# A change to a kernel

A Trainium2 kernel in raw Bass. Each change is traced through the code before it is run; then its result is given, and at the end why.

## The inputs

From the reference program:

~~~python
D_MODEL = 1024
BATCH = 1
SEQ = 1024
DEPTH = 1
DEC_BATCH = 8
DEC_SEQ = 1
PAST_LEN = 8192
PAGE_SIZE = 128
HG_DK = 64
HG_DV = 64
HG_HEADS = D_MODEL // 256
HG_KW = HG_HEADS * HG_DK
HG_WIDTH = HG_HEADS * HG_DV
HG_CHUNK = 16
MB_HEADDIM = 64
MB_HEADS = D_MODEL // 128
MB_DINNER = MB_HEADS * MB_HEADDIM
MB_GROUPS = 2
MB_DSTATE = 64
MB_CONV = 4
MB_CONV_DIM = MB_DINNER + 2 * MB_GROUPS * MB_DSTATE
MB_CHUNK = 128
RW_HEAD = 64
RW_HEADS = D_MODEL // 256
RW_WIDTH = RW_HEADS * RW_HEAD
RW_W_LORA = 32
RW_A_LORA = 32
RW_G_LORA = 64
RW_SHIFT_DIM = 3 * RW_WIDTH + RW_W_LORA + RW_A_LORA + RW_G_LORA
RW_GN_EPS = 64e-5
MIX_WIDTH = HG_WIDTH + MB_DINNER + RW_WIDTH
HG_IN = 2 * HG_KW + 2 * HG_WIDTH
MB_IN = MB_DINNER + MB_CONV_DIM + MB_HEADS
IN_DIM = HG_IN + MB_IN + RW_SHIFT_DIM
D_FF = ((8 * D_MODEL // 3 + 255) // 256) * 256
N_MOD = 6
RMS_EPS = 1e-6
kernel_name = "hymba_hgrn2_ssd_rwkv7_adaln_step"
~~~

The reference program's inputs, by name, type and shape:

~~~text
x_prompt: float32 [1, 1024, 1024]
x_sample: float32 [8, 1, 1024]
state_hgrn: float32 [1, 8, 4, 64, 64]
state_ssm: float32 [1, 8, 8, 64, 64]
state_conv: float32 [1, 8, 3, 768]
state_wkv: float32 [1, 8, 4, 64, 64]
state_shift: float32 [1, 8, 896]
c_prompt: float32 [1, 1024]
c_sample: float32 [8, 1024]
w_ada: float32 [1, 1024, 6144]
b_ada: float32 [1, 6144]
g_norm1: float32 [1, 1024]
w_in: float32 [1, 1024, 3208]
hg_lb_logits: float32 [1, 256]
hg_norm_g: float32 [1, 256]
mb_conv_w: float32 [1, 4, 768]
mb_conv_b: float32 [1, 768]
mb_dt_bias: float32 [1, 8]
mb_A_log: float32 [1, 8]
mb_D: float32 [1, 8]
mb_norm_g: float32 [1, 512]
rw_mu: float32 [1, 896]
rw_w0: float32 [1, 256]
rw_w2: float32 [1, 32, 256]
rw_a0: float32 [1, 256]
rw_a2: float32 [1, 32, 256]
rw_g2: float32 [1, 64, 256]
rw_k_k: float32 [1, 256]
rw_k_a: float32 [1, 256]
rw_r_k: float32 [1, 4, 64]
rw_ln_g: float32 [1, 256]
rw_ln_b: float32 [1, 256]
w_out: float32 [1, 1024, 1024]
g_norm2: float32 [1, 1024]
w_gate: float32 [1, 1024, 2816]
w_up: float32 [1, 1024, 2816]
w_down: float32 [1, 2816, 1024]
g_final: float32 [1024]
~~~

## The kernel

This version passes the check below. Parts that the changes do not touch are left out, as marked.

~~~python
from contextlib import ExitStack
import concourse.bass as bass
from concourse import mybir
F32 = mybir.dt.float32
F32R = mybir.dt.float32r
ALU = mybir.AluOpType
ACT = mybir.ActivationFunctionType
AX = mybir.AxisListType
P = 128
D = 1024
KT = D // P
SEQ = 1024
NS = 8
T = SEQ + NS
NCH = 3
CH = T // NCH
BLK = 128
NB = SEQ // BLK
HG0, MZ0, MX0, DT0, RW0 = 0, 1024, 1536, 2304, 2312
RW_DIM = 896
CONV_DIM = 768
# ... lines 22 to 26 left out
FCW = [384, 320, 328]
# ... lines 28 to 35 left out
HLEV = [1, 2, 4, 8, 16]
# ... lines 37 to 56 left out
RW_DVE = ['masked', 'inv0', 'inv1', 'inv2', 'inv3', 'inv4', 'inv5', 'W1', 'U0', 'S0', 'U1', 'S1']
# ... lines 58 to 60 left out
RWP_DVE = ['o', 'centred', 'out']
# ... lines 62 to 73 left out
PRE_DVE = ['nabs', 'dta', 'es', 'twice']
# ... lines 75 to 84 left out
def step(steps, name, b=0):
    return b * len(steps) + steps.index(name) + 1
def dense_plan():
    ada = [('ada', (g, k, h)) for g in (1, 2) for k in range(KT) for h in range(2)]
    rw = [('rw', t) for t in range(7)] + [('dt', 0)]
    mb = [('z', t) for t in range(4)] + [('hgg', t) for t in range(2)] + [('xbc', t) for t in range(6)]
    hg = [('hg', t) for t in range(6)]
# ... lines 92 to 121 left out
def kernel_program(nc, ins, outs):
    (y_p, y_s, hg_p, hg_s, ssm_p, ssm_s, conv_p, conv_s, wkv_p, wkv_s, shift_p, shift_s) = outs
    (x_prompt, x_sample, state_hgrn, state_ssm, state_conv, state_wkv, state_shift, c_prompt, c_sample, w_ada, b_ada,
     g_norm1, w_in, hg_norm_g, mb_conv_w, mb_conv_b, mb_dt_bias, mb_A_log, mb_D, mb_norm_g, rw_mu, rw_w0, rw_w2, rw_a0,
     rw_a2, rw_g2, rw_k_k, rw_k_a, rw_r_k, rw_ln_g, rw_ln_b, w_out, g_norm2, w_gate, w_up, w_down, g_final) = ins
# ... lines 127 to 140 left out
    QUANTA, FIRSTQ, LASTQ = [], {}, {}
# ... lines 142 to 154 left out
    SPLIT = [u for u, (k, _) in enumerate(UNITS) if k != 'ada']
    SIDX = {u: i for i, u in enumerate(SPLIT)}
    QP1 = LASTQ[SPLIT[sum(u < N1 for u in SPLIT) - 1]] + 1
# ... lines 158 to 163 left out
        kind, arg = UNITS[u]
# ... lines 165 to 176 left out
    EV = {'act': [], 'dve': [], 'ada': []}
    for q, (u, _) in enumerate(QUANTA):
        if UNITS[u][0] != 'ada' or UNITS[u][1][1:] == (KT - 1, 1):
            EV[evac_engine(q)].append(q)
    EVN = {q: i + (2 if e == 'ada' else 1) for e in EV for i, q in enumerate(EV[e])}
# ... lines 182 to 192 left out
    with ctx:
        def sem(name):
            return ctx.enter_context(nc.semaphore(name))
        lo = nc.sbuf_base
        hi = nc.sbuf_usable_end
        class Region:
            def __init__(self, base, limit):
                self.at, self.limit = -(-base // 64) * 64, limit
            def t(self, name, shape, dtype=F32, size=4):
                n = size
                for s in shape[1:]:
                    n *= s
                self.at = -(-self.at // 32) * 32
                out = nc.alloc_sbuf_tensor_at(name, shape, dtype, offset=self.at)
                self.at += n
                assert self.at <= self.limit, (name, self.at, self.limit)
                return out
        keep = Region(lo, hi)
        ident = keep.t("ident", [P, P])
        ones = keep.t("ones", [P, P])
        headsum = keep.t("headsum", [P, P])
        triu = keep.t("triu", [P, P])
# ... lines 215 to 219 left out
        DTZ = keep.t("DTZ", [P, 9, 8])
# ... lines 221 to 232 left out
        OMKA = keep.t("OMKA", [P, 2])
# ... lines 234 to 237 left out
        h_end = hreg.at
        p1 = Region(h_end, hi)
        WHI1 = [p1.t(f"WHI1_{i}", [P, KT, P], F32R) for i in range(NSPL1)]
        WLO1 = [p1.t(f"WLO1_{i}", [P, KT, P], F32R) for i in range(NSPL1)]
        MIX = p1.t("MIX", [P, KT, T])
        mix_end = p1.at
# ... lines 244 to 253 left out
        H1 = [p0b.t(f"H1_{i}", [P, KT, CH]) for i in range(2)]
        p0c = Region(h_at, h_end)
# ... lines 256 to 264 stand in the diff
        RS = p1.t("RS", [P, 2, BLK])
# ... lines 266 to 270 left out
        pr_at = -(-p1.at // 32) * 32
        PR = p1.t("PR", [P, 7, T + 1])
        arr_at = p1.at
# ... lines 274 to 294 left out
        ST = p1.t("ST", [P, 2, 64])
# ... lines 296 to 301 left out
        SHF = p1.t("SHF", [P, 7, NS])
        SCV = p1.t("SCV", [P, 6, 24])
        XL = p1.t("XL", [P, 6, 11])
        STG = [p1.t(f"STG{i}", [P, 3 + CH]) for i in range(2)]
        ACC = [p1.t(f"ACC{i}", [P, CH]) for i in range(1)]
        SGT = p1.t("SGT", [P, CH])
# ... lines 308 to 316 stand in the diff
        HE = r2.t("HE", [P, 2, BLK])
# ... lines 318 to 320 left out
        HBb = r2.t("HBb", [P, 2, BLK])
# ... lines 322 to 331 left out
        HD = r2.t("HD", [P, 6, 2, BLK])
        hw = Region(hw_at, r2.at)
        HSH = r2.t("HSH", [P, 5, 2, 64])
# ... lines 335 to 354 stand in the diff
        DTE = r2.t("DTE", [P, 9, 8])
        ACOL = r2.t("ACOL", [P, 8, 8])
        ES = r2.t("ES", [P, 8, 8])
        ED = r2.t("ED", [P, 8, 8])
        EDG = r2.t("EDG", [P, 8, 4])
        DTW = r2.t("DTW", [P, 2, 8, 2])
# ... lines 361 to 367 stand in the diff
        HAH = r2b.t("HAH", [P, KT, FCW[0]], F32R)
        HAL = r2b.t("HAL", [P, KT, FCW[0]], F32R)
# ... lines 370 to 385 stand in the diff
        SHB = r2b.t("SHB", [P, 6, NS])
        SHN = r2b.t("SHN", [P, 2, NS])
# ... lines 388 to 448 left out
        BK8 = [ctx.enter_context(nc.psum_tensor(f"bank{i}", [P, 512], F32)) for i in range(8)]
        def par(name, j=0, n=1):
            return PAR[:, COL[name] + j:COL[name] + j + n]
# ... lines 452 to 461 left out
        dense_done = sem("dense_done")
        evac = {'act': sem("evac_act"), 'dve': sem("evac_dve"), 'ada': sem("evac_ada")}
# ... lines 464 to 487 left out
        st_turned = sem("st_turned")
        dt_done = sem("dt_done")
        dt_read = sem("dt_read")
        conv_done = sem("conv_done")
        stg_out = [sem(f"stg_out{i}") for i in range(2)]
        acc_out = sem("acc_out")
# ... lines 494 to 496 left out
        rw_dve = sem("rw_dve")
        rw_pe = sem("rw_pe")
        rw_act = sem("rw_act")
        rwp_dve = sem("rwp_dve")
# ... lines 501 to 509 left out
        hs_in = sem("hs_in")
# ... lines 511 to 516 stand in the diff
        mbf_pe = sem("mbf_pe")
# ... lines 518 to 521 left out
        mb_dve = sem("mb_dve")
# ... lines 523 to 534 left out
        pre_dve = sem("pre_dve")
        pre_pe = sem("pre_pe")
        pre_act = sem("pre_act")
        pre_dma = sem("pre_dma")
# ... lines 539 to 560 left out
        silu_s = sem("silu_s")
        silu_m = sem("silu_m")
        xbs_ready = sem("xbs_ready")
# ... lines 564 to 569 left out
            def link(ins):
                count[0] += 1
                ins.then_inc(own, 1)
                eng.wait_ge(own, count[0])
            return link
        def end_phase(eng, k, wait=True):
            eng.drain().then_inc(phase, 1)
            if wait:
                eng.wait_ge(phase, 4 * (k + 1))
        def rws_at(engine):
            counter, steps = {'dve': (smp_dve, SMP_DVE), 'pe': (smp_pe, SMP_PE), 'act': (smp_act, SMP_ACT)}[engine]
            def at(name):
                return counter, steps.index(name) + 1
            return at
# ... lines 584 to 626 left out
        PLAN1 = []
# ... lines 628 to 648 left out
        left = list(range(q_rw_end, QP1))
        rw_list = [('rw_' + n, 0) for n in ('mix', 'lin', 'lora', 'gates', 'rs', 'decays', 'decay')]
        for b in range(NB):
            for n, at in (('turn1', b), ('mean', b - 1), ('turn2', b), ('var', b - 1), ('mix', b + 1), ('inv1', b),
                          ('out', b - 1), ('lin', b + 1), ('inv2', b), ('lora', b + 1), ('inv3', b), ('gates', b + 1),
                          ('inv4', b), ('rs', b + 1), ('decays', b + 1), ('inv5', b), ('decay', b + 1), ('fold', b),
# ... lines 655 to 662 stand in the diff
                if left:
                    q = left.pop(0)
                    PLAN1.extend([('split', i) for i in splits_at.get(q, []) if SPLIT[i] < N1])
                    PLAN1.append(('mm', q))
                    if q > q_rw_end:
                        PLAN1.append(('ev', q - 1))
        spread = []
        for item in rw_list:
# ... lines 671 to 675 left out
            if item[0] == 'rw_o' and spread[-1:] == [left[0] - 1 if left else QP1 - 1]:
                PLAN1.append(('ev', spread[-1] - 1))
                PLAN1.extend([('split', i) for i in splits_at.get(spread[-1], []) if SPLIT[i] < N1])
# ... lines 679 to 693 stand in the diff
# ... lines 694 to 753 left out
# ... lines 754 to 760 stand in the diff
                    continue
                PLAN2.append(item)
                if item == ('hg_att', 0):
# ... lines 764 to 770 stand in the diff
                    PLAN2.append(('mm', late.pop(0)))
# ... lines 772 to 787 left out
        while ffn:
            item = ffn.pop(0)
# ... lines 790 to 806 left out
        LO_BY = {}
        for arg in range(n1s):
            LO_BY[arg] = 'dve' if arg == 0 or FIRSTQ[SPLIT[arg - 1]] < q_rw_end else 'pool'
        for at, (what, arg) in enumerate(PLAN2):
# ... lines 811 to 834 left out
        def _(pool):
# ... lines 836 to 916 left out
            def stage_out(q):
# ... lines 918 to 922 left out
                cols = slice(c * CH, (c + 1) * CH)
# ... lines 924 to 938 stand in the diff
                elif what == 'dt':
# ... lines 940 to 953 stand in the diff
# ... lines 954 to 963 left out
            for t in range(6):
                pool.dma_start(XB[t][:, :], xbd[t]).then_inc(mb_loaded[t], 16)
            load_hg(1)
# ... lines 967 to 973 stand in the diff
# ... lines 974 to 980 left out
            for what, arg in PLAN2:
# ... lines 982 to 1060 left out
                elif what == 'mix_final':
                    pool.wait_ge(hg_dve, step(HG_DVE, 'out', NB - 1))
                    load_x(12, XTOK3)
                    load_x(13, XTOK3)
# ... lines 1065 to 1071 stand in the diff
                                           STF[64 * r:64 * r + 64, :, 64 * gr:64 * gr + 64]).then_inc(out_dma, 16)
# ... lines 1073 to 1085 left out
        def _(pe):
            mm = nc.tensor.matmul
            def turn(out, in_, n):
                return nc.tensor.transpose(out, in_, ident[0:n, 0:n])
# ... lines 1090 to 1242 left out
            def rw(stage, b):
# ... lines 1244 to 1361 left out
                elif stage == 'var':
                    pe.wait_ge(*VP('centred'))
                    head_sums(BK8[3][:, 2 * BLK:4 * BLK], MIX[:, 6:8, b * BLK:(b + 1) * BLK], BLK).then_inc(rwp_pe, 1)
# ... lines 1365 to 1367 left out
            def rws0():
                pe.wait_ge(rwf_dve, step(RWF_DVE, 'clamped', NB - 1))
# ... lines 1370 to 1386 stand in the diff
                elif what == 'spread':
                    part[:] = arg, 0
# ... lines 1389 to 1408 stand in the diff
                def A(name):
# ... lines 1410 to 1465 left out
            def mb(stage, b):
# ... lines 1467 to 1470 left out
                if stage == 'turn':
# ... lines 1472 to 1478 stand in the diff
                    for t in range(4):
# ... lines 1480 to 1482 left out
                    mm(M2[:, 0:P], XB[4][64:P, t_], XB[5][64:P, t_], start=True, stop=True).then_inc(mbf_pe, 1)
# ... lines 1484 to 1588 left out
            def y_last(i):
# ... lines 1590 to 1597 left out
                t, t0 = xtile(i)
                for k in range(KT):
# ... lines 1600 to 1609 stand in the diff
                elif what == 'half':
                    dense(*arg)
# ... lines 1612 to 1618 stand in the diff
                elif what[:3] == 'mb_':
# ... lines 1620 to 1633 left out
        def _(act):
# ... lines 1635 to 1637 left out
            def tables(name):
                if loaded[0] != name:
                    loaded[0] = name
                    a.preload_act_table_set(name)
            LN_EXP, LN_SET = 'natural_log_exp_and_others', 'natural_log'
            GATES_SET, SILU_SET = 'sigmoid_and_others', 'silu_and_others'
            HP = [slice(0, 64), slice(64, P)]
            def split_hi(i):
                u = SPLIT[i]
                nk = unit_k(u)
                act.wait_ge(raw_loaded[u % NRAW], 16 * (u // NRAW + 1))
                if SPREV[i] is not None:
                    act.wait_ge(dense_done, LASTQ[SPLIT[SPREV[i]]] + 1)
                a.copy(w_split(i)[0][:, 0:nk, :], RAW[u % NRAW][:, 0:nk, :]).then_inc(w_hi, 1)
# ... lines 1652 to 1811 left out
            def rw(stage, b):
# ... lines 1813 to 1858 left out
                elif stage == 'fold':
                    act.wait_ge(*T_('T1'))
                    a.copy(T1S[:, :, :].rearrange("p c t -> p (c t)"), BK8[5][:, 0:256]).then_inc(rw_act, 1)
                    act.wait_ge(*T_('PT'))
                    a.copy(PTS[:, :, :].rearrange("p c t -> p (c t)"), BK8[6][:, 0:256]).then_inc(rw_act, 1)
# ... lines 1864 to 1883 stand in the diff
                    act.wait_ge(pre_dma, 32)
                    a.activation(AEX[:, :], AEX[:, :], ACT.Exp).then_inc(pre_act, 1)
                    act.wait_ge(pre_dve, PRE_DVE.index('nabs') + 1)
                    link(a.activation(DTE[:, :, :], DTN[:, :, :], ACT.Exp))
                    a.activation(DTE[:, :, :], DTE[:, :, :], ACT.Ln, bias=1.0).then_inc(pre_act, 1)
                elif part == 'dta':
                    act.wait_ge(pre_dve, PRE_DVE.index('dta') + 1)
                    a.activation(DTE[:, :, :], DTA[:, :, :], ACT.Exp).then_inc(pre_act, 1)
# ... lines 1892 to 1907 stand in the diff
# ... lines 1908 to 1911 left out
            def hg(stage, b):
                def V(name):
                    return hg_dve, step(HG_DVE, name, b)
                def T_(name):
# ... lines 1916 to 1925 stand in the diff
                elif stage == 'att':
                    act.wait_ge(*T_('turned'))
                    a.copy(HVT[:, :, :].rearrange("p j t -> p (j t)"), BK8[0][:, 0:256])
                    a.copy(HKT[:, :, :].rearrange("p j t -> p (j t)"), BK8[0][:, 256:512]).then_inc(hg_act, 1)
                    act.wait_ge(hg_act, step(HG_ACT, 'turned', b))
                    if b == 0:
                        act.wait_ge(pre_pool, 1)
                    for s in range(4):
                        t = slice(32 * s, 32 * s + 32)
                        last = a.copy(HVD[t, :, s, :], HVT[t, :, :])
                    last.then_inc(hg_act, 1)
                elif stage == 'sq':
                    act.wait_ge(*T_('ssq'))
# ... lines 1939 to 1944 stand in the diff
# ... lines 1945 to 1959 left out
            def sample(what):
# ... lines 1961 to 2011 left out
                elif what == 'sm9':
                    tables(LN_EXP)
# ... lines 2014 to 2024 stand in the diff
# ... lines 2025 to 2051 left out
        def _(dve):
# ... lines 2053 to 2055 left out
            def split_lo(i):
                u = SPLIT[i]
                nk = unit_k(u)
                dve.wait_ge(w_hi, i + 1)
                if i and LO_BY[i - 1] != 'dve':
                    dve.wait_ge(w_lo, i)
                whi, wlo = w_split(i)
                v.tensor_tensor(wlo[:, 0:nk, :], RAW[u % NRAW][:, 0:nk, :], whi[:, 0:nk, :].bitcast(F32),
                                ALU.subtract).then_inc(w_lo, 1)
# ... lines 2065 to 2326 left out
                    link(v.tensor_scalar(kp[:, j, 0:w], sg[:, 2 + j, 0:w], par('rw_k_a', j), OMKA[:, j:j + 1],
                                         ALU.mult, ALU.add))
# ... lines 2329 to 2337 left out
            def rw(stage, b):
# ... lines 2339 to 2449 left out
                elif stage == 'out':
                    dve.wait_ge(rwp_act, step(RWP_ACT, 'var', b))
# ... lines 2452 to 2454 left out
                                               ALU.add)
# ... lines 2456 to 2500 stand in the diff
                    link(v.tensor_tensor(DTZ[:, :, :], DTZ[:, :, :], DTB[:, :].unsqueeze(1).broadcast_to([P, 9, 8]),
                                         ALU.add))
                    v.scalar_tensor_tensor(DTN[:, :, :], DTZ[:, :, :], -1.0, DTZ[:, :, :], ALU.mult, ALU.min).then_inc(
                        pre_dve, 1)
                elif part == 'dta':
                    dve.wait_ge(pre_act, PRE_ACT.index('soft') + 1)
                    link(v.scalar_tensor_tensor(DT[:, :, :], DTZ[:, :, :], 0.0, DTE[:, :, :], ALU.max, ALU.add))
                    v.scalar_tensor_tensor(DTA[:, :, :], DT[:, :, :], -1.0, AEX[:, :].unsqueeze(1).broadcast_to([P, 9, 8]),
# ... lines 2509 to 2516 stand in the diff
                    for i, src in enumerate((DT, DTE)):
                        v.tensor_copy(DTW[:, i, :, :], src[:, 8, :].unsqueeze(2).broadcast_to([P, 8, 2]))
                    for gr in range(2):
# ... lines 2520 to 2525 stand in the diff
            def hg_logf(hf, hk, hl, HB):
# ... lines 2527 to 2532 stand in the diff
                    last = v.scalar_tensor_tensor(MIX[:, j, cols], ho[:, j, :], par('hg_norm_g', j), MIX[:, j, cols],
                                                  ALU.mult, ALU.mult)
                last.then_inc(s, 1)
            def hg(stage, b):
# ... lines 2537 to 2547 left out
                elif stage == 'gate':
# ... lines 2549 to 2551 left out
                    hg_logf(HF, HK, HL, HB).then_inc(hgf_dve, 1)
# ... lines 2553 to 2567 stand in the diff
                    dve.wait_ge(hgf_act, step(HGF_ACT, 'exps', b))
# ... lines 2569 to 2613 left out
                elif stage == 'out':
                    dve.wait_ge(*A('rs'))
# ... lines 2616 to 2621 stand in the diff
                                                  ALU.add)
# ... lines 2623 to 2628 left out
            def mb(stage, b):
# ... lines 2630 to 2635 left out
                M0, M1, M2 = BK8[4:7]
# ... lines 2637 to 2670 left out
            def sample(what):
# ... lines 2672 to 2777 left out
                elif what == 'sm8':
# ... lines 2779 to 2782 left out
                    v.tensor_tensor(SYS[:, :, :], SYS[:, :, :], MIX[:, 2:6, SEQ:T], ALU.mult).then_inc(ms_dve, 1)
                elif what == 'sm9':
# ... lines 2785 to 2795 stand in the diff
                elif what[:3] == 'mb_':
                    mb(what[3:], arg)
# ... lines 2798 to 2804 stand in the diff
# ... lines 2805 to 2824 left out
def kernel(**inputs):
# ... lines 2826 to 2830 left out
    for name in IN_NAMES:
        arr = np.ascontiguousarray(inputs[name])
        arrays[f"in_{name}"] = arr
        args.append(nc.dram_tensor(f"in_{name}", arr.shape, mybir.dt.from_np(arr.dtype), kind="ExternalInput").ap())
# ... lines 2835 to 2838 left out
~~~

## The check

Each version is built for the chip and then run in the instruction-level simulator with its race detector on. The run must end, and the outputs must be finite and agree with the reference within bounds. A version can fail by a data race, a semaphore race, a deadlock, NaN or inf, wrong values, a read of memory that it has not written, or a refusal by the build. The simulator fills memory that was never written with NaN and refuses most reads of bytes that still belong to an earlier tile.

## Change 1, to the kernel above

~~~diff
--- before.py
+++ after.py
@@ -256,9 +256,12 @@
         XTOK = [p0c.t(f"XTOK_{i}", [P, D]) for i in range(9)]
         C9 = p0c.t("C9", [9, 2, D])
         XSQ = p0c.t("XSQ", [P, D])
+        mx_at = p1.at
         MX = p1.t("MX", [P, 7, BLK])
+        la_at = p1.at
         LA = p1.t("LA", [P, 3, BLK])
         SG = p1.t("SG", [P, 4, BLK])
+        gt_at = p1.at
         GT2 = [p1.t(f"GT{i}", [P, 2, BLK]) for i in range(2)]
         KK = p1.t("KK", [P, 2, BLK])
         T2 = p1.t("T2", [P, 2, BLK])
@@ -308,9 +311,9 @@
         SCT = Region(ar_at, ar_end).t("SCT", [3 * NS, CONV_DIM])
         SHT = Region(ar_at + 4 * CONV_DIM, ar_end).t("SHT", [NS, RW_DIM])
         DTF = Region(ar_at + 4 * (CONV_DIM + RW_DIM), ar_end).t("DTF", [8, T])
-        FST, FSH, FCV = [nc.alloc_sbuf_tensor_at(n, shape, F32, offset=-(-(pr_at + 4 * t * (T + 1)) // 32) * 32)
-                         for t, (n, shape) in enumerate((("FST", [64, 2, P]), ("FSH", [9, RW_DIM]),
-                                                         ("FCV", [11, CONV_DIM])))]
+        FST = Region(pr_at, arr_at).t("FST", [64, 2, P])
+        FSH = Region(mx_at, la_at).t("FSH", [9, RW_DIM])
+        FCV = Region(la_at, gt_at).t("FCV", [11, CONV_DIM])
         r2 = Region(h_at, h_end)
         HB0 = r2.t("HB0", [P, 6, BLK])
         HN = r2.t("HN", [P, 2, BLK])
@@ -335,20 +338,7 @@
         HO = r2.t("HO", [P, 2, BLK])
         HT = r2.t("HT", [P, 2, BLK])
         HR = r2.t("HR", [P, 2, BLK])
-        mw_at = r2.at
-        XD = r2.t("XD", [P, 8, 64])
-        XDE = r2.t("XDE", [P, 8, 64])
-        BT = r2.t("BT", [P, P])
-        CBM = r2.t("CBM", [P, 2, P])
-        SEG = r2.t("SEG", [P, 8, P])
-        MM = r2.t("MM", [P, 8, P])
-        E2 = r2.t("E2", [P, 4, P])
-        CE = r2.t("CE", [P, 4, P])
-        mw = Region(mw_at, r2.at)
-        STt = r2.t("STt", [P, 4, 64])
-        YS = r2.t("YS", [P, 4, BLK])
-        T4 = r2.t("T4", [P, 4, BLK])
-        RM = r2.t("RM", [P, 2, BLK])
+        XB = [r2.t(f"XB{t}", [P, T]) for t in range(6)]
         DT = r2.t("DT", [P, 9, 8])
         DTA = r2.t("DTA", [P, 9, 8])
         DTN = r2.t("DTN", [P, 9, 8])
@@ -361,7 +351,6 @@
         DTB = r2.t("DTB", [P, 8])
         AEX = r2.t("AEX", [P, 8])
         XTOK3 = [hw.t(f"XTOK3_{i}", [P, D]) for i in range(2)]
-        w1 = Region(h_end, mix_end - 4 * KT * T)
         r2b = Region(mix_end, hi)
         XTA = r2b.t("XTA", [P, KT, FCW[0]])
         ha_at = r2b.at
@@ -370,16 +359,24 @@
         ha = Region(ha_at, r2b.at)
         XTOK2 = [ha.t(f"XTOK2_{i}", [P, D]) for i in range(2)]
         ADT2 = ha.t("ADT2", [P, 512])
-        sf_at = r2b.at
         SGF = [r2b.t(f"SGF{i}", [P, FCW[0]]) for i in range(2)]
         GU = [r2b.t(f"GU{i}", [P, FCW[0]]) for i in range(2)]
         SQT = [r2b.t(f"SQT{i}", [P, FCW[0]]) for i in range(2)]
         SSA = r2b.t("SSA", [P, FCW[0]])
         RBA = r2b.t("RBA", [P, FCW[0]])
-        sf = Region(sf_at, r2b.at)
-        PSG = [w1.t("PSG0", [P, T]), sf.t("PSG1", [P, T])]
         xb_at = r2b.at
-        XB = [r2b.t(f"XB{t}", [P, T]) for t in range(6)]
+        XD = r2b.t("XD", [P, 8, 64])
+        XDE = r2b.t("XDE", [P, 8, 64])
+        BT = r2b.t("BT", [P, P])
+        CBM = r2b.t("CBM", [P, 2, P])
+        SEG = r2b.t("SEG", [P, 8, P])
+        MM = r2b.t("MM", [P, 8, P])
+        E2 = r2b.t("E2", [P, 4, P])
+        CE = r2b.t("CE", [P, 4, P])
+        STt = r2b.t("STt", [P, 4, 64])
+        YS = r2b.t("YS", [P, 4, BLK])
+        T4 = r2b.t("T4", [P, 4, BLK])
+        RM = r2b.t("RM", [P, 2, BLK])
         XTB = Region(xb_at, r2b.at).t("XTB", [P, KT, FB])
         XBS = r2b.t("XBS", [P, 6, NS])
         STF = r2b.t("STF", [P, 2, P])
@@ -511,6 +508,8 @@
         out_dma = sem("out_dma")
         fin_pe = sem("fin_pe")
         fin_dve = sem("fin_dve")
+        fin_act = sem("fin_act")
+        xb_act = sem("xb_act")
         hgf_dve = sem("hgf_dve")
         hgf_act = sem("hgf_act")
         mbf_dve = sem("mbf_dve")
@@ -655,8 +654,13 @@
                           ('seq0', b), ('seq1', b), ('o', b)):
                 if 0 <= at < NB:
                     rw_list.append(('rw_' + n, at))
-        rw_list += [('rw_' + n, NB - 1) for n in ('mean', 'var', 'out')]
+        rw_end = [('rw_' + n, NB - 1) for n in ('mean', 'var', 'out')]
         BEHIND = {'turn1': 1, 'turn2': 1, 'lin': 1, 'gates': 1, 'rs': 1, 'decay': 1}
+        ENTRY = {'mean': [('ev', QP1 - 1)],
+                 'inv2': [('fin_shift', 0)], 'inv3': [('fin_conv', 0), ('hg_logits', 0)], 'inv4': [('pre', 'nabs')],
+                 'fold': [('hg_gate', 0), ('hg_low', 0), ('xsilu', 0)], 'seq0': [('pre', 'dta')],
+                 'o': [('hg_high', 0), ('pre', 'es'), ('fin_state', 0)]}
+        TAIL = {'mean': [('hg_levels', 0)], 'out': [('pre', 'twice')]}
         silu = list(range(3 * 6))
         def fill1(n):
             for _ in range(n):
@@ -679,15 +683,16 @@
             if item == ('rw_gates', NB - 1):
                 PLAN1.append(('rws0', 0))
             fill1(BEHIND.get(item[0][3:], 0))
+            if item[1] == NB - 1 or item == ('rw_mean', NB - 2):
+                PLAN1.extend(ENTRY.get(item[0][3:], []))
             if item[0] in ('rw_lin', 'rw_inv2', 'rw_lora', 'rw_inv3') and silu and (
-                    item[1] >= (4 if item[0] in ('rw_lin', 'rw_lora') else 3)):
+                    item[1] >= 3 and item[1] < (NB if item[0] in ('rw_lin', 'rw_lora') else NB - 1)):
                 PLAN1.append(('silu', silu.pop(0)))
-        assert not silu
-        fill1(len(left))
-        PLAN1.append(('ev', QP1 - 1))
-        PLAN1.append(('rw_final', 0))
-        PLAN2 = [('pre', 'nabs'), ('hg_logits', 0), ('pre', 'dta'), ('hg_gate', 0), ('pre', 'es'), ('xsilu', (0, 3)),
-                 ('hg_levels', 0), ('pre', 'twice'), ('xsilu', (3, 6))]
+        assert not silu and not left
+        for item in rw_end:
+            PLAN1.append(item)
+            PLAN1.extend(TAIL.get(item[0][3:], []))
+        PLAN2 = []
         late = list(range(QP1, QP2))
         ffn = [('mixsplit', 0), ('split', n1s), ('split', n1s + 1), ('pause', 0)]
         queued, later = [], []
@@ -754,7 +759,7 @@
         FILL = {'hg_att': 2, 'mb_decay': 2, 'hg_o': 2, 'mb_prod': 2, 'mb_turn': 2, 'hg_levels': 2}
         for b in range(NB):
             items = [('hg_att', b), ('hg_state', b), ('mb_decay', b), ('hg_o', b), ('hg_logits', b + 1), ('mb_prod', b),
-                     ('hg_sq', b), ('hg_gate', b + 1), ('mb_turn', b + 1), ('mb_sq', b), ('hg_out', b),
+                     ('hg_sq', b), ('hg_gate', b + 1), ('hg_low', b + 1), ('hg_high', b + 1), ('mb_turn', b + 1), ('mb_sq', b), ('hg_out', b),
                      ('hg_levels', b + 1), ('mb_out', b), ('hg_x', b)]
             for item in items:
                 if item[1] == NB or (item[0] == 'hg_x' and b > 2):
@@ -764,7 +769,7 @@
                     PLAN2.append(('mb_turn', 0))
                 if b > 2:
                     fill(FILL.get(item[0], 0))
-                elif item[0] not in ('hg_logits', 'hg_out', 'hg_x') and late:
+                elif item[0] not in ('hg_logits', 'hg_gate', 'hg_low', 'hg_out', 'hg_x') and late:
                     group, part, half = UNITS[QUANTA[late[0]][0]][1]
                     if (part, half) == (0, 0) and group > 1:
                         PLAN2.append(('adt', group - 1))
@@ -924,15 +929,6 @@
                 if kind == 'xbc':
                     pool.wait_ge(conv_done, r + 1)
                     pool.dma_start(xbd[t, :, cols], ACC[0][:, :]).then_inc(acc_out, 16)
-            def rw_final(_):
-                pool.wait_ge(fin_dve, 1)
-                pool.dma_start(wkv_p[0, 0].rearrange("(j h) v k -> v j h k", h=2),
-                               FST[:, :, :].rearrange("v j (h k) -> v j h k", h=2)).then_inc(out_dma, 16)
-                pool.dma_start(shift_p[0], FSH[0:1, :]).then_inc(out_dma, 16)
-                pool.dma_start(shift_s[0], FSH[1:9, :]).then_inc(out_dma, 16)
-                pool.dma_start(conv_p[0, 0], FCV[0:3, :]).then_inc(out_dma, 16)
-                pool.dma_start(conv_s[0, :, 2, :], FCV[3:11, :]).then_inc(out_dma, 16)
-                pool.dma_start(conv_s[0, :, 0:2, :], state_conv[0, :, 1:3, :]).then_inc(out_dma, 16)
             for what, arg in PLAN1:
                 if what == 'ev':
                     stage_out(arg)
@@ -940,14 +936,12 @@
                     pool.wait_ge(dt_read, 1)
                 elif what == 'split' and LO_BY[arg] == 'pool':
                     split_rest(arg)
-                elif what == 'rw_final':
-                    rw_final(arg)
-            pool.wait_ge(acc_out, 16 * 18)
+            pool.wait_ge(dense_done, QP1)
+            pool.dma_start(DTB[:, :], mb_dt_bias.broadcast_to([P, 8])).then_inc(pre_dma, 16)
+            pool.dma_start(AEX[:, :], mb_A_log.broadcast_to([P, 8])).then_inc(pre_dma, 16)
             for s in range(2):
                 pool.wait_ge(stg_out[s], 16 * 9)
-            end_phase(pool, 1)
-            pool.dma_start(DTB[:, :], mb_dt_bias.broadcast_to([P, 8])).then_inc(pre_dma, 16)
-            pool.dma_start(AEX[:, :], mb_A_log.broadcast_to([P, 8])).then_inc(pre_dma, 16)
+            pool.wait_ge(acc_out, 16 * 18)
             def load_hg(b):
                 if b >= 2:
                     pool.wait_ge(hg_pe, step(HG_PE, 'att', b - 2))
@@ -967,7 +961,16 @@
             link(g.memset(HSH[:, :, :, :], 0.0))
             link(g.memset(HAD[:, :, :], 0.0))
             link(g.memset(HVD[:, :, :, :], 0.0))
+            end_phase(pool, 1)
             g.memset(STt[:, :, :], 0.0).then_inc(pre_pool, 1)
+            pool.wait_ge(fin_act, 3)
+            pool.dma_start(wkv_p[0, 0].rearrange("(j h) v k -> v j h k", h=2),
+                           FST[:, :, :].rearrange("v j (h k) -> v j h k", h=2)).then_inc(out_dma, 16)
+            pool.dma_start(shift_p[0], FSH[0:1, :]).then_inc(out_dma, 16)
+            pool.dma_start(shift_s[0], FSH[1:9, :]).then_inc(out_dma, 16)
+            pool.dma_start(conv_p[0, 0], FCV[0:3, :]).then_inc(out_dma, 16)
+            pool.dma_start(conv_s[0, :, 2, :], FCV[3:11, :]).then_inc(out_dma, 16)
+            pool.dma_start(conv_s[0, :, 0:2, :], state_conv[0, :, 1:3, :]).then_inc(out_dma, 16)
             pool.wait_ge(out_dma, 6 * 16)
             pool.dma_start(SHB[:, :, :], hgd[:, :, SEQ:T].rearrange("t p c -> p t c")).then_inc(hs_in, 16)
             pool.wait_ge(pre_dve, PRE_DVE.index('twice') + 1)
@@ -1065,7 +1068,7 @@
                     for h in range(2):
                         pool.dma_start(hg_p[0, 0].rearrange("(j h) k v -> h k j v", h=2)[h],
                                        HSH[64 * h:64 * h + 64, 4, :, :]).then_inc(out_dma, 16)
-                    pool.wait_ge(fin_dve, 2)
+                    pool.wait_ge(fin_dve, 1)
                     for r in range(2):
                         for gr in range(2):
                             pool.dma_start(ssm_p[0, 0].rearrange("(g a r) p n -> g r p a n", g=2, a=2)[gr, r],
@@ -1370,17 +1373,30 @@
                 pe.wait_ge(*rws_at('dve')('squared'))
                 pe.wait_ge(*rws_at('act')('lora_in'))
                 lora(NS, SLA, ST2).then_inc(smp_pe, 1)
-            def rw_final():
-                pe.wait_ge(rwp_dve, step(RWP_DVE, 'out', NB - 1))
-                pe.wait_ge(*rws_at('dve')('clamped'))
-                pe.wait_ge(*rws_at('act')('rs'))
+            def fin_shift():
+                pe.wait_ge(evac['act'], EVN[QP1 - 1])
+                pe.wait_ge(rw_dve, step(RW_DVE, 'inv1', NB - 1))
+                for t in range(7):
+                    last = turn(BK8[t // 4][0:9, (t % 4) * P:(t % 4) * P + P], PR[:, t, SEQ:SEQ + 9], P)
+                last.then_inc(fin_pe, 1)
+            def fin_conv():
+                pe.wait_ge(conv_done, 18)
+                pe.wait_ge(fin_act, 1)
+                for t in range(6):
+                    last = turn(BK8[t // 4][0:11, (t % 4) * P:(t % 4) * P + P], XL[:, t, :], P)
+                last.then_inc(fin_pe, 1)
+            def fin_state():
+                pe.wait_ge(rw_dve, step(RW_DVE, 'S1', NB - 1))
+                pe.wait_ge(fin_act, 2)
                 for j in range(2):
-                    turn(BK8[3][0:64, j * P:(j + 1) * P], ST[:, j, :], P)
-                for t in range(7):
-                    turn(BK8[4 + t // 4][0:9, (t % 4) * P:(t % 4) * P + P], PR[:, t, SEQ:SEQ + 9], P)
-                for t in range(6):
-                    last = turn(BK8[6 + t // 4][0:11, (t % 4) * P:(t % 4) * P + P], XL[:, t, :], P)
+                    last = turn(BK8[0][0:64, j * P:(j + 1) * P], ST[:, j, :], P)
                 last.then_inc(fin_pe, 1)
+            def pre():
+                pe.wait_ge(pre_dve, PRE_DVE.index('dta') + 1)
+                pe.wait_ge(rw_dve, step(RW_DVE, 'inv1', NB - 1))
+                mm(BK8[2][:, 0:64], triu[:, :], DTA[:, 0:8, :].rearrange("p b h -> p (b h)"), start=True, stop=True)
+                mm(BK8[2][:, 64:128], ones[:, :], DTA[:, 0:8, :].rearrange("p b h -> p (b h)"), start=True,
+                   stop=True).then_inc(pre_pe, 1)
             for what, arg in PLAN1:
                 if what == 'mm':
                     dense(arg)
@@ -1389,20 +1405,21 @@
                 elif what == 'dt':
                     rw_init()
                     dt_proj()
-                elif what[:3] == 'rw_' and what != 'rw_final':
+                elif what[:3] == 'rw_':
                     rw(what[3:], arg)
                 elif what == 'rws0':
                     rws0()
-                elif what == 'rw_final':
-                    rw_final()
+                elif what == 'fin_shift':
+                    fin_shift()
+                elif what == 'fin_conv':
+                    fin_conv()
+                elif what == 'fin_state':
+                    fin_state()
+                elif what == 'pre' and arg == 'dta':
+                    pre()
             end_phase(pe, 1)
             H0, H1 = BK8[0:2]
             M0, M1, M2 = BK8[4:7]
-            def pre():
-                pe.wait_ge(pre_dve, PRE_DVE.index('dta') + 1)
-                mm(M0[:, 0:64], triu[:, :], DTA[:, 0:8, :].rearrange("p b h -> p (b h)"), start=True, stop=True)
-                mm(M0[:, 64:128], ones[:, :], DTA[:, 0:8, :].rearrange("p b h -> p (b h)"), start=True,
-                   stop=True).then_inc(pre_pe, 1)
             def hg(stage, b):
                 def V(name):
                     return hg_dve, step(HG_DVE, name, b)
@@ -1472,7 +1489,7 @@
                     if b:
                         pe.wait_ge(mb_dve, step(MB_DVE, 'S', b - 1))
                     else:
-                        pe.wait_ge(silu_m, 24)
+                        pe.wait_ge(xb_act, 6)
                         pe.wait_ge(pre_dve, PRE_DVE.index('es') + 1)
                         pe.wait_ge(pre_act, PRE_ACT.index('ed') + 1)
                     t_ = slice(b * BLK, (b + 1) * BLK)
@@ -1600,10 +1617,7 @@
                     last = turn(BK8[YB[2 * (i % 2) + k // 4]][0:n, (k % 4) * P:(k % 4 + 1) * P], t[:, k, t0:t0 + n], P)
                 last.then_inc(y_turned, 1)
             for what, arg in PLAN2:
-                if what == 'pre':
-                    if arg == 'dta':
-                        pre()
-                elif what == 'mm':
+                if what == 'mm':
                     dense(arg)
                 elif what == 'adt':
                     ada_turn(arg)
@@ -1612,7 +1626,7 @@
                 elif what == 'sum':
                     chunk_sum(arg)
                 elif what == 'x':
-                    pe.wait_ge(fin_dve, 2)
+                    pe.wait_ge(fin_dve, 1)
                     turn_x(9 + arg, XTOK3)
                 elif what[:3] == 'hg_':
                     hg(what[3:], arg)
@@ -1864,20 +1878,6 @@
                 elif stage == 'var':
                     act.wait_ge(rwp_pe, step(RWP_PE, 'var', b))
                     var_scale(BLK).then_inc(rwp_act, 1)
-            for what, arg in PLAN1:
-                if what == 'split':
-                    split_hi(arg)
-                elif what == 'ev':
-                    bring_out(arg)
-                elif what == 'silu':
-                    tables(GATES_SET)
-                    if arg:
-                        act.wait_ge(silu_m, arg)
-                    a.activation(SGT[:, :], MIX[:, arg // 3, (arg % 3) * CH:(arg % 3 + 1) * CH],
-                                 ACT.Sigmoid).then_inc(silu_s, 1)
-                elif what[:3] == 'rw_' and what != 'rw_final':
-                    rw(what[3:], arg)
-            end_phase(act, 1)
             def pre(part):
                 tables(LN_EXP)
                 if part == 'nabs':
@@ -1892,16 +1892,24 @@
                 elif part == 'es':
                     act.wait_ge(pre_dve, PRE_DVE.index('es') + 1)
                     a.activation(ES[:, :, :], ES[:, :, :], ACT.Exp)
-                    a.activation(ED[:, :, :].rearrange("p b h -> p (b h)"), BK8[4][:, 64:128], ACT.Exp).then_inc(pre_act, 1)
-            def x_gate(t0, t1):
-                tables(GATES_SET)
-                for t in range(t0, t1):
+                    a.activation(ED[:, :, :].rearrange("p b h -> p (b h)"), BK8[2][:, 64:128], ACT.Exp).then_inc(pre_act, 1)
+            def x_silu():
+                tables(SILU_SET)
+                for t in range(6):
                     act.wait_ge(mb_loaded[t], 16)
-                    if t >= 2:
-                        act.wait_ge(silu_m, 18 + t - 1)
-                    a.activation(PSG[t % 2][:, :], XB[t][:, :], ACT.Sigmoid).then_inc(silu_s, 1)
-                if t1 == 6:
-                    tables(LN_EXP)
+                    a.activation(XB[t][:, :], XB[t][:, :], ACT.Silu).then_inc(xb_act, 1)
+            def fin(stage):
+                if stage == 'shift':
+                    act.wait_ge(fin_pe, 1)
+                    a.copy(FSH[:, 0:512], BK8[0][0:9, :])
+                    a.copy(FSH[:, 512:896], BK8[1][0:9, 0:384]).then_inc(fin_act, 1)
+                elif stage == 'conv':
+                    act.wait_ge(fin_pe, 2)
+                    a.copy(FCV[:, 0:512], BK8[0][0:11, :])
+                    a.copy(FCV[:, 512:768], BK8[1][0:11, 0:256]).then_inc(fin_act, 1)
+                elif stage == 'state':
+                    act.wait_ge(fin_pe, 3)
+                    a.copy(FST[:, :, :].rearrange("v j k -> v (j k)"), BK8[0][0:64, 0:256]).then_inc(fin_act, 1)
             def soft(he, hn, hl):
                 link(a.activation(he[:, :, :], hn[:, :, :], ACT.Exp))
                 return a.activation(hl[:, :, :], he[:, :, :], ACT.Ln, bias=1.0)
@@ -1916,10 +1924,13 @@
                     return hg_pe, step(HG_PE, name, b)
                 if stage == 'logits':
                     act.wait_ge(hgf_dve, step(HGF_DVE, 'nabs', b))
+                    tables(LN_EXP)
                     soft(HE, HN, HL).then_inc(hgf_act, 1)
                 elif stage == 'gate':
                     act.wait_ge(hgf_dve, step(HGF_DVE, 'logf', b))
                     a.activation(HK[:, :, :], HK[:, :, :], ACT.Exp).then_inc(hgf_act, 1)
+                elif stage == 'high':
+                    tables(LN_EXP)
                     act.wait_ge(hgf_dve, step(HGF_DVE, 'diffs', b))
                     a.activation(HX2[b % 2][:, :, :], HBb[:, :, :], ACT.Exp)
                     a.activation(HD[:, :, :, :], HD[:, :, :, :], ACT.Exp).then_inc(hgf_act, 1)
@@ -1939,6 +1950,28 @@
                     ssq_scale(BLK, BK8[1], HR, 64).then_inc(hg_act, 1)
                 elif stage == 'x':
                     x_half(9 + b, *xtile(b))
+            for what, arg in PLAN1:
+                if what == 'split':
+                    split_hi(arg)
+                elif what == 'ev':
+                    bring_out(arg)
+                elif what == 'silu':
+                    tables(GATES_SET)
+                    if arg:
+                        act.wait_ge(silu_m, arg)
+                    a.activation(SGT[:, :], MIX[:, arg // 3, (arg % 3) * CH:(arg % 3 + 1) * CH],
+                                 ACT.Sigmoid).then_inc(silu_s, 1)
+                elif what[:3] == 'rw_':
+                    rw(what[3:], arg)
+                elif what[:3] == 'hg_':
+                    hg(what[3:], arg)
+                elif what == 'pre':
+                    pre(arg)
+                elif what == 'xsilu':
+                    x_silu()
+                elif what[:4] == 'fin_':
+                    fin(what[4:])
+            end_phase(act, 1)
             def mb(stage, b):
                 def V(name):
                     return mb_dve, step(MB_DVE, name, b)
@@ -2014,11 +2047,7 @@
                     act.wait_ge(*ms_at('pe')('ssq'))
                     ssq_scale(NS, S, SRM, 256).then_inc(ms_act, 1)
             for what, arg in PLAN2:
-                if what == 'pre':
-                    pre(arg)
-                elif what == 'xsilu':
-                    x_gate(*arg)
-                elif what == 'adt':
+                if what == 'adt':
                     ada_act(arg)
                 elif what[:3] == 'hg_':
                     hg(what[3:], arg)
@@ -2456,45 +2485,6 @@
                     link(last)
                     link(v.tensor_tensor(OS, OS, BON, ALU.add))
                     v.tensor_tensor(MO, OS, GT2[b % 2][:, :, :], ALU.mult).then_inc(rwp_dve, 1)
-            def rw_final():
-                dve.wait_ge(fin_pe, 1)
-                v.tensor_copy(FST[:, :, :].rearrange("v j k -> v (j k)"), BK8[3][0:64, 0:256])
-                v.tensor_copy(FSH[:, 0:512], BK8[4][0:9, :])
-                v.tensor_copy(FSH[:, 512:896], BK8[5][0:9, 0:384])
-                v.tensor_copy(FCV[:, 0:512], BK8[6][0:11, :])
-                v.tensor_copy(FCV[:, 512:768], BK8[7][0:11, 0:256]).then_inc(fin_dve, 1)
-            for what, arg in PLAN1:
-                if what == 'split':
-                    if LO_BY[arg] == 'dve':
-                        split_lo(arg)
-                elif what == 'ev':
-                    bring_out(arg)
-                elif what == 'silu':
-                    x = MIX[:, arg // 3, (arg % 3) * CH:(arg % 3 + 1) * CH]
-                    dve.wait_ge(silu_s, arg + 1)
-                    v.tensor_tensor(x, x, SGT[:, :], ALU.mult).then_inc(silu_m, 1)
-                elif what == 'dt':
-                    dve.wait_ge(st_turned, 1)
-                    v.tensor_copy(SCV[:, :, :].rearrange("p t c -> p (t c)"), BK8[3][:, 0:144])
-                    v.tensor_copy(SHF[:, :, :].rearrange("p t c -> p (t c)"), BK8[3][:, 160:216])
-                    link(v.tensor_scalar(OMKA[:, :], par('rw_k_a', 0, 2), -1.0, 1.0, ALU.mult, ALU.add))
-                    dve.wait_ge(dt_done, 1)
-                    v.tensor_copy(DTZ[:, :, :].rearrange("p b h -> p (b h)"), BK8[4][:, 0:72]).then_inc(dt_read, 1)
-                    dve.wait_ge(dt_read, 1)
-                elif what[:3] == 'rw_' and what != 'rw_final':
-                    rw(what[3:], arg)
-                elif what == 'rw_final':
-                    rw_final()
-            end_phase(dve, 1)
-            def x_gate(t0, t1):
-                for t in range(t0, t1):
-                    dve.wait_ge(silu_s, 18 + t + 1)
-                    v.tensor_tensor(XB[t][:, :], XB[t][:, :], PSG[t % 2][:, :], ALU.mult).then_inc(silu_m, 1)
-                if t1 == 6:
-                    dve.wait_ge(silu_m, 24)
-                    for t in range(6):
-                        last = v.tensor_copy(XBS[:, t, :], XB[t][:, SEQ:T])
-                    last.then_inc(xbs_ready, 1)
             def pre(part):
                 if part == 'nabs':
                     dve.wait_ge(pre_dma, 32)
@@ -2509,8 +2499,8 @@
                                            ALU.mult, ALU.mult).then_inc(pre_dve, 1)
                 elif part == 'es':
                     dve.wait_ge(pre_pe, 1)
-                    link(v.tensor_copy(ACOL[:, :, :].rearrange("p b h -> p (b h)"), BK8[4][:, 0:64]))
-                    v.tensor_tensor(ES[:, :, :].rearrange("p b h -> p (b h)"), BK8[4][:, 64:128],
+                    link(v.tensor_copy(ACOL[:, :, :].rearrange("p b h -> p (b h)"), BK8[2][:, 0:64]))
+                    v.tensor_tensor(ES[:, :, :].rearrange("p b h -> p (b h)"), BK8[2][:, 64:128],
                                     ACOL[:, :, :].rearrange("p b h -> p (b h)"), ALU.subtract).then_inc(pre_dve, 1)
                 elif part == 'twice':
                     dve.wait_ge(pre_act, PRE_ACT.index('ed') + 1)
@@ -2520,6 +2510,10 @@
                         last = v.tensor_copy(EDG[HP[gr], :, :], ED[HP[gr], :, 4 * gr:4 * gr + 4])
                     last.then_inc(pre_dve, 1)
                     dve.wait_ge(pre_dve, PRE_DVE.index('twice') + 1)
+                    dve.wait_ge(xb_act, 6)
+                    for t in range(6):
+                        last = v.tensor_copy(XBS[:, t, :], XB[t][:, SEQ:T])
+                    last.then_inc(xbs_ready, 1)
             def hg_nabs(hn, HB):
                 f = HB[:, 2:4, :]
                 return v.scalar_tensor_tensor(hn[:, :, :], f, -1.0, f, ALU.mult, ALU.min)
@@ -2527,6 +2521,13 @@
                 f = HB[:, 2:4, :]
                 link(v.scalar_tensor_tensor(hf[:, :, :], f, 0.0, hl[:, :, :], ALU.min, ALU.subtract))
                 return v.tensor_tensor(hk[:, :, :], hf[:, :, :], f, ALU.subtract)
+            def hg_diffs(lv):
+                n = HLEV[lv]
+                x = HBb[:, :, :].rearrange("p j t -> p (j t)").rearrange("p (b e r) -> p b e r", e=2, r=n)
+                d = HD[:, lv, :, :].rearrange("p j t -> p (j t)").rearrange("p (b e r) -> p b e r", e=2, r=n)
+                ref = x[:, :, 0, n - 1:n].broadcast_to([P, BLK // n, n])
+                v.tensor_tensor(d[:, :, 0, :], ref, x[:, :, 0, :], ALU.subtract)
+                v.tensor_tensor(d[:, :, 1, :], x[:, :, 1, :], ref, ALU.subtract)
             def hg_out(ho, hr, cols, s):
                 link(v.tensor_tensor(ho[:, :, :], ho[:, :, :], hr[:, :, :], ALU.mult))
                 for j in range(2):
@@ -2553,15 +2554,13 @@
                     dve.wait_ge(hgf_dve, step(HGF_DVE, 'logf', b))
                     for j in range(2):
                         link(v.tensor_tensor_scan(HBb[:, j, :], CM32[:, :], HF[:, j, :], 0.0, ALU.mult, ALU.add))
-                    cum = HBb[:, :, :].rearrange("p j t -> p (j t)")
-                    for lv, n in enumerate(HLEV):
-                        x = cum.rearrange("p (b e r) -> p b e r", e=2, r=n)
-                        d = HD[:, lv, :, :].rearrange("p j t -> p (j t)").rearrange("p (b e r) -> p b e r", e=2, r=n)
-                        nb = 2 * BLK // (2 * n)
-                        ref = x[:, :, 0, n - 1:n].broadcast_to([P, nb, n])
-                        v.tensor_tensor(d[:, :, 0, :], ref, x[:, :, 0, :], ALU.subtract)
-                        v.tensor_tensor(d[:, :, 1, :], x[:, :, 1, :], ref, ALU.subtract)
-                    x = cum.rearrange("p (b r) -> p b r", r=32)
+                elif stage == 'low':
+                    for lv in range(2):
+                        hg_diffs(lv)
+                elif stage == 'high':
+                    for lv in range(2, len(HLEV)):
+                        hg_diffs(lv)
+                    x = HBb[:, :, :].rearrange("p j t -> p (j t)").rearrange("p (b r) -> p b r", r=32)
                     v.tensor_tensor(HD[:, 5, :, :].rearrange("p j t -> p (j t)").rearrange("p (b r) -> p b r", r=32),
                                     x[:, :, 31:32].broadcast_to([P, 8, 32]), x, ALU.subtract).then_inc(hgf_dve, 1)
                 elif stage == 'levels':
@@ -2616,6 +2615,31 @@
                     hg_out(HO, HR, slice(b * BLK, (b + 1) * BLK), hg_dve)
                 elif stage == 'x':
                     x_half(9 + b, *xtile(b))
+            for what, arg in PLAN1:
+                if what == 'split':
+                    if LO_BY[arg] == 'dve':
+                        split_lo(arg)
+                elif what == 'ev':
+                    bring_out(arg)
+                elif what == 'silu':
+                    x = MIX[:, arg // 3, (arg % 3) * CH:(arg % 3 + 1) * CH]
+                    dve.wait_ge(silu_s, arg + 1)
+                    v.tensor_tensor(x, x, SGT[:, :], ALU.mult).then_inc(silu_m, 1)
+                elif what == 'dt':
+                    dve.wait_ge(st_turned, 1)
+                    v.tensor_copy(SCV[:, :, :].rearrange("p t c -> p (t c)"), BK8[3][:, 0:144])
+                    v.tensor_copy(SHF[:, :, :].rearrange("p t c -> p (t c)"), BK8[3][:, 160:216])
+                    link(v.tensor_scalar(OMKA[:, :], par('rw_k_a', 0, 2), -1.0, 1.0, ALU.mult, ALU.add))
+                    dve.wait_ge(dt_done, 1)
+                    v.tensor_copy(DTZ[:, :, :].rearrange("p b h -> p (b h)"), BK8[4][:, 0:72]).then_inc(dt_read, 1)
+                    dve.wait_ge(dt_read, 1)
+                elif what[:3] == 'rw_':
+                    rw(what[3:], arg)
+                elif what[:3] == 'hg_':
+                    hg(what[3:], arg)
+                elif what == 'pre':
+                    pre(arg)
+            end_phase(dve, 1)
             def mb_skip(ys, x, ybank):
                 for t in range(4):
                     last = v.scalar_tensor_tensor(ys[:, t, :], x(t), par('mb_D', t), ybank(t), ALU.mult,
@@ -2785,11 +2809,7 @@
                     dve.wait_ge(*ms_at('act')('rs'))
                     mb_out(SYS, SRM, slice(SEQ, T), ms_dve)
             for what, arg in PLAN2:
-                if what == 'pre':
-                    pre(arg)
-                elif what == 'xsilu':
-                    x_gate(*arg)
-                elif what == 'adt':
+                if what == 'adt':
                     modulate(arg)
                 elif what[:3] == 'hg_':
                     hg(what[3:], arg)
@@ -2798,7 +2818,7 @@
                 elif what in SAMPLES:
                     sample(what)
                 elif what == 'mix_final':
-                    dve.wait_ge(fin_pe, 2)
+                    dve.wait_ge(fin_pe, 4)
                     v.tensor_copy(STF[:, :, :].rearrange("p a x -> p (a x)"), BK8[0][:, 0:256]).then_inc(fin_dve, 1)
                 elif what == 'x':
                     x_half(9 + arg, *xtile(arg))
~~~

### Trace

1. Hunks in order.
 - `mx_at`, `la_at`, `gt_at` are recorded. `FST` stays at `pr_at`; `FSH` goes onto MX, `FCV` onto LA+SG.
 - The mb work tiles XD..RM leave r2 for r2b. XB goes from r2b to r2. `mw`, `w1`, `sf` and PSG are gone.
 - New semaphores are `fin_act` and `xb_act`.
 - The plan gains `rw_end`, ENTRY and TAIL; the silu window changes; PLAN2 starts empty and gains `hg_low`, `hg_high`.
 - Pool: `rw_final` is dropped, loads and memsets come before `end_phase(pool, 1)`, output DMAs after `fin_act` 3.
 - PE: `fin_shift`, `fin_conv`, `fin_state` on banks 0 and 1, `pre` on bank 2.
 - ACT: `x_silu`, `fin`, stage `high`. DVE: `pre` and `hg` run in PLAN1; `hg_diffs` is split.
 - `fin_dve` 2 becomes 1 and `fin_pe` 2 becomes 4.

2. Space. XB is 6*1032*4 = 24768 B. The moved tiles are 2048+2048+512+1024+4096+4096+2048+2048 = 17920, plus 1024+2048+2048+1024 = 6144, so 24064. r2 grows 704 B and r2b shrinks 704 B. The r2 total cannot be formed, since several tile lines are left out.

3. Does `Region` rounding to 64 break the exact fit of FSH? FSH is 896*4 = 3584 B and MX is 7*128*4 = 3584 B, so there is no slack. WHI/WLO tiles are 4096 B and MIX is 33024 = 64*516, so `mix_end` is a multiple of 64. Unless an unseen p1 tile stands before MX, `mx_at` is too. FCV needs 3072 of LA+SG = 3584. FST needs 1024 B and covers PR tile 0, columns 0 to 255.

4. Are MX, LA and SG dead when overwritten? `rw_mix`, `lin`, `lora`, `gates`, `decays` run at `b + 1`, so block 7's uses in these stages come in trip b = 6. FSH is written at `inv2` of block 7 after `fin_pe` 1, and PE reached that only after its own reads and after `pe.wait_ge(rw_dve, step(RW_DVE, 'inv1', NB - 1))`, which follows DVE's use of SG. FCV comes later still. The sample path has its own SLA; its hidden lines are not judged. FST is written only after `fin_state`'s wait for `S1` of block 7, while `fin_shift` reads columns 1024 to 1032.

5. Silu count. `lin` and `lora` with blocks 3 to 7 give 10; `inv2` and `inv3` with 3 to 6 give 8: 18, so the list empties. The first one now comes at `lin` 3, in trip 2. Fills by then: 4 in the prologue, 12 in trips 0 and 1, then turn1, turn2, lin: 19. `ev` trails by one, so at least 18 quanta are out. z takes 12 and hgg 6, exactly the gate tiles silu 0 to 5 read, if no ada quantum is mixed in (that order is left out).

6. Is `('ev', QP1 - 1)` placed after its `mm`? It follows `rw_mean` of NB-2 in trip 7, with turn1's fill before it. BEHIND supplies 4+42+1 = 47 fills, plus the `spread` quanta of hidden lines. `assert not left` only checks the end; turn2 of block 7 can still fill once. The count cannot be settled from the printed lines.

7. Banks. `fin_shift` overwrites banks 0 and 1. It waits `evac['act']` for the last quantum. `fin_conv` waits `fin_act` 1, `fin_state` waits `fin_act` 2, so bank 0 is read before each rewrite. Bank 2 for `pre` waits inv1 of block 7; whether a later rw stage uses bank 2 is left out. Columns 0:64 and 64:128 match the new reads in `es`. Two `start=True` groups in one bank are each one matmul, so clearing bits loses nothing, by the rule the Trainium skill gives for PSUM.

8. r2 aliases H. What orders phase-1 writes into it after the dense reads? Pool issues DTB and AEX after `pool.wait_ge(dense_done, QP1)`. DVE's `pre nabs` waits `pre_dma` 32, ACT's `x_silu` waits `mb_loaded[t]`. The block 0 hg load is in hidden lines after the same wait, and the later stages chain from it. Pool's memsets follow the wait too, while STt, which lies over phase-1 tiles, is cleared after `end_phase(pool, 1)`.

9. XB data: the loads come after `stg_out` 144 and `acc_out` 288, so DRAM `xbd` has landed. The in-place Silu increments `xb_act` to 6; `mb turn` and the XBS copy wait for 6.

10. XBS lies in r2b over phase-1 buffers and is written before `end_phase(dve, 1)`. Offset from `mix_end`: 36864+12288+24064 = 73216. Could STG there still be read? `twice` follows DVE `out` of block 7, which waits ACT `var`, which waits PE `var`, after PE's `fin_state` and `fin_conv`. STG DMAs were finished before the XB loads, hence before `xb_act` 6. That transitive chain covers each such reader.

11. ACT tables. `x_silu` loads SILU_SET at `fold` of block 7. `pre('dta')` starts with `tables(LN_EXP)`, `high` calls it again, and the last `var` comes after both. `hg gate` runs before `xsilu`, with LN_EXP from `pre nabs`. No exponent meets the wrong set.

12. Waits in a circle? Order is shared: logits (inv3), nabs (inv4), gate, low, xsilu (fold), dta (seq0), high, es, state (o), levels (mean), twice (out). Each wait names an earlier or same entry: DVE `dta` on `soft`, PE `pre` on `dta`, DVE `es` on `pre_pe`, ACT on `es`, DVE `twice` on `ed`. Pool waits `fin_act` 3 after its barrier, and nobody in phase 1 is seen waiting for `out_dma`. `pre_pool` rises only after the barrier: the printed waiter is ACT `att` in PLAN2, safe. A `pre_pool` wait inside the DVE `levels` stage would hang, but those lines are left out.

13. PE no longer runs `hg_levels` 0: its PLAN1 loop has no `hg_` branch. The PE stages named in the plan are att, state, o, sq and x; a levels branch there is not seen.

14. `hg_diffs`: with n = 1, 128 blocks of e = 2; BLK//n = 128 matches the old 2*BLK//(2n). Levels 0 and 1 in `low`, 2 to 4 plus slice 5 in `high`, then one `diffs` increment. DVE completes in queue order, and the scan results carry `link`. HD of block b is read by DVE `levels` before `low` of b+1. ACT still waits `diffs` before its exponent, so all six slices are there.

15. Counters: `fin_pe` reaches 1, 2, 3, then mix_final makes 4; `fin_dve` is only raised in mix_final, so 1. XTB now overlays the mb tiles. Its late writes follow `fin_dve` 1, after DVE's mb work. FILL count: `hg_gate` leaves and `hg_high` joins, so one dense slot per block stays.

16. Weighing. No printed line shows a fault. The riskiest new access is the XBS write over phase-1 memory, closed by `dve.wait_ge(xb_act, 6)` and the `var` chain. The open places are bank 2's later use, the fill count before `ev`, a `pre_pool` wait in `levels`, and the 704 B in r2. The forecast is that the version passes.

Verdict before the run: it passes the check (chance of passing: 72 in 100).

### Result

The version passed the check. It also gave the right result on a Trainium2 chip.

## Why change 1 passed

A near version failed with a data race:

~~~text
PsumBankConflict: PSUM bank conflict (core 0): PE WRITE(bank0) and the earlier DVE READ(bank0) both use PSUM bank 0, partitions 0-31, and nothing orders them: the earlier instruction is DVE instruction #1432 and engine PE is only synchronized with DVE instructions through #1431.
Prior Instruction I-18807 : DVE TensorCopy wait:S[fin_pe]>=2 out=[dt.float32@STF_221_set:[[256, 128], [1, 256]]] in=[dt.float32@bank0_set:[[512, 128], [1, 256]]]  update:S[fin_dve]++1
[cut]
~~~

From that version to this one:

~~~diff
--- before.py
+++ after.py
@@ -2819,5 +2819,5 @@
                     sample(what)
                 elif what == 'mix_final':
-                    dve.wait_ge(fin_pe, 2)
+                    dve.wait_ge(fin_pe, 4)
                     v.tensor_copy(STF[:, :, :].rearrange("p a x -> p (a x)"), BK8[0][:, 0:256]).then_inc(fin_dve, 1)
                 elif what == 'x':
~~~

The change gives `fin_pe` two more increments. Before, `rw_final` raised it once and the final state turn made 2. Now `fin_shift`, `fin_conv` and `fin_state` raise it to 1, 2 and 3, all in PLAN1, so the turn for `mix_final` makes 4. DVE must therefore use `dve.wait_ge(fin_pe, 4)` before it copies `BK8[0][:, 0:256]` to `STF`.

The near version differs only there. Its message shows I-18807, DVE TensorCopy, waiting `S[fin_pe]>=2`. `fin_conv` already meets that value, so the wait does not hold the copy for the new turn. PE was synchronized with DVE only through #1431, while the copy is #1432; a PE write of bank 0 is unordered with it. That write is likely one of the final turns, since the message does not name it. The copy could also take bytes from before the turn; the values were not run.

The rule comes from the code: a wait threshold counts every earlier increment of its semaphore. The Trainium skill's PSUM page adds that two engines on one bank and quadrant must be ordered. `fin_dve` loses its phase-1 increment, so both its waits correctly fall from 2 to 1.

The trace in hindsight. The forecast was right. Step 15 decided it: it counted `fin_pe` to 4 and `fin_dve` to 1, though step 16 gave the greatest risk to `XBS` instead. Step 5 is false in "exactly the gate tiles silu 0 to 5 read": 18 quanta are six tiles of three, read by silu 0 to 17. Step 15 misnames the place of the dense slot: `FILL` names neither `hg_gate` nor `hg_high`, and the slot moves through the exclusion tuple of the `elif` branch, for `b` up to 2; its conclusion of one slot stands. The other sums hold: 24768, 24064, 704, 47 fills and 73216 bytes.

Steps 2, 6, 7, 12 and 13 left doubts on unprinted lines: the r2 space, the fill count before `ev`, later use of bank 2, a `pre_pool` wait in `levels`, and PE's lack of a levels branch. The pass settles these for this build and run. Step 15's fourth increment also rested on a left-out PE line; the near message supports it indirectly.

To carry over. When a change splits or moves a stage that increments a shared counting semaphore, recount every later threshold on it, including those for unrelated work near the end, and check which earlier increment could already satisfy an old value.
